# A change to a kernel

A Trainium2 kernel in raw Bass. Each change is traced through the code before it is run; then its result is given, and at the end why.

## The inputs

From the reference program:

~~~python
D_MODEL = 1024
BATCH = 1
SEQ = 512
DEPTH = 1
CHUNK = 128
SGU_HEADS = 8
SGU_HEAD_DIM = D_MODEL // SGU_HEADS
SGU_WIDTH = SGU_HEADS * SGU_HEAD_DIM
POOL_WINDOWS = (2, 4, 8, 16)
POOL_GROUPS = len(POOL_WINDOWS)
POOL_WIDTH = D_MODEL
POOL_GROUP_DIM = POOL_WIDTH // POOL_GROUPS
N_BRANCHES = 2
SPLIT_SGU = 2 * SGU_WIDTH
SPLIT_POOL = SPLIT_SGU + POOL_WIDTH
IN_WIDTH = SPLIT_POOL + N_BRANCHES * D_MODEL
N_EXPERTS = 16
N_EXPERT_GROUPS = 4
EXPERTS_PER_GROUP = N_EXPERTS // N_EXPERT_GROUPS
TOP_K = 2
D_EXPERT = D_MODEL // 2
N_MOD = 6
EPS = 1e-6
kernel_name = 'hybrid_sgu_pool_grouped_moe_adaln'
_drawn_inputs = setup_inputs
def setup_inputs(seed: int = 0) -> dict:
    key = jax.random.key(seed)
    ks = jax.random.split(key, 24)
    f32 = jnp.float32
    nrm = lambda k, shape, s: jax.random.normal(k, shape, f32) * s
    L, D = DEPTH, D_MODEL
    return {
        'x': nrm(ks[0], (BATCH, SEQ, D), 1.0),
        'c': nrm(ks[1], (BATCH, D), 1.0),
        'w_ada': nrm(ks[2], (L, D, N_MOD * D), 0.5 * D ** -0.5),
        'b_ada': nrm(ks[3], (L, N_MOD * D), 0.02),
        'norm_mix_g': 1.0 + nrm(ks[4], (L, D), 0.02),
        'w_in': nrm(ks[5], (L, D, IN_WIDTH), D ** -0.5),
        'v_norm_g': 1.0 + nrm(ks[6], (L, SGU_WIDTH), 0.02),
        'sgu_w': nrm(ks[7], (L, SGU_HEADS, CHUNK, CHUNK), CHUNK ** -0.5),
        'sgu_b': 1.0 + nrm(ks[8], (L, SGU_HEADS, CHUNK), 0.1),
        'pool_w': nrm(ks[9], (L, POOL_GROUPS, POOL_GROUP_DIM, POOL_GROUP_DIM), POOL_GROUP_DIM ** -0.5),
        'pool_scale': 1.0 + nrm(ks[10], (L, POOL_WIDTH), 0.1),
        'w_branch_a': nrm(ks[11], (L, SGU_WIDTH, D), SGU_WIDTH ** -0.5),
        'w_branch_b': nrm(ks[12], (L, POOL_WIDTH, D), POOL_WIDTH ** -0.5),
        'w_out': nrm(ks[13], (L, D, D), D ** -0.5),
        'norm_ffn_g': 1.0 + nrm(ks[14], (L, D), 0.02),
        'router_w': nrm(ks[15], (D, N_EXPERTS), D ** -0.5),
        'router_bias': nrm(ks[16], (N_EXPERTS,), 0.01),
        'w_exp_gate': nrm(ks[17], (L, N_EXPERTS, D, D_EXPERT), D ** -0.5),
        'w_exp_up': nrm(ks[18], (L, N_EXPERTS, D, D_EXPERT), D ** -0.5),
        'w_exp_down': nrm(ks[19], (L, N_EXPERTS, D_EXPERT, D), D_EXPERT ** -0.5),
        'final_norm_g': 1.0 + nrm(ks[20], (D,), 0.02),
    }
def setup_inputs(seed=0):
    import zlib
    import numpy as np
    out = dict(_drawn_inputs(seed))
    spreads = {}
    factors = {'norm_mix_g': 6.159,
     'v_norm_g': 17.753,
     'final_norm_g': 8.116,
     'norm_ffn_g': 8.0,
     'router_bias': 4.248}
    for name, (base, spread) in spreads.items():
        noise = np.random.default_rng([zlib.crc32(name.encode()), seed]).standard_normal(out[name].shape)
        drawn = base * np.exp(spread * noise) if base else spread * noise
        out[name] = jnp.asarray(drawn.astype(out[name].dtype))
    for name, factor in factors.items():
        out[name] = (out[name] * factor).astype(out[name].dtype)
    return out
~~~

## The kernel

This version passes the check below. Parts that the changes do not touch are left out, as marked.

~~~python
from contextlib import ExitStack
import concourse.bass as bass
from concourse import mybir
F32 = mybir.dt.float32
F32R = mybir.dt.float32r
I32 = mybir.dt.int32
ALU = mybir.AluOpType
ACT = mybir.ActivationFunctionType
AX_X = mybir.AxisListType.X
ds = bass.ds
P = 128
SEQ = 512
NT = SEQ // P
D = 1024
ND = D // P
NH = 8
E = 16
# ... lines 18 to 22 left out
CH = 2048
CC = CH // ND
RING_A = 4
RING = 6
V0, U0, P0, G0, O0 = 0, 4, 8, 12, 28
M0 = 32
# ... lines 29 to 35 left out
TILES_MAX = E + 8
LAST_BANK = 2
SKIP = 2048
LEAST = 1.1754943508222875e-38
FIN_X = (4, 5, 6, 8)
def tokens_moe_kernel(nc, A, out):
# ... lines 42 to 56 left out
    with ctx:
        def sb(name, shape, dt=F32):
            return ctx.enter_context(nc.sbuf_tensor(name, shape, dt))
        def sem(name):
            return ctx.enter_context(nc.semaphore(name))
        ps = ctx.enter_context(nc.psum_tensor("ps", [P, 8, 512], F32))
        ident = sb("ident", [P, P])
        ones = sb("ones", [P, P])
        before = sb("before", [P, P])
        signal = sb("signal", [1, RING, E])
        raw = sb("raw", [P, RING, CH])
        wsplit = sb("wsplit", [P, RING, 2, CH], F32R)
        with nc.sbuf_tensor("hT", [P, 2, ND, SEQ], F32R) as hT:
            pass
        hgT = sb("hgT", [P, 2, ND, P], F32R)
        aT = sb("aT", [P, 2, NF, P], F32R)
        aT_last = hgT[:, :, 0:NF, :]
        with nc.sbuf_tensor("below_tail", [P, 3 * D], F32), nc.sbuf_tensor("tail_sel", [P, 2, SEQ], F32R) as tail_sel:
            pass
        with nc.sbuf_tensor("below_sel", [P, 3 * D], F32), nc.sbuf_tensor("sel", [P, NT, P], F32R) as sel:
# ... lines 77 to 82 stand in the diff
        ones_r = sb("ones_r", [P, P], F32R)
        r_mask = sb("r_mask", [P, (NT + 1) * E], F32R)
        router = sb("router", [P, ND, E])
        cols = sb("cols", [P, 48])
        c_silu = sb("c_silu", [P, ND])
        mod_cols = sb("mod_cols", [P, 16])
        gain = sb("gain", [P, ND])
# ... lines 90 to 97 left out
        pos1 = sb("pos1", [P, NT, E])
        info = sb("info", [P, NT, E, 4], F32R)
        base = sb("base", [P, TILES_MAX])
        expert_of = sb("expert_of", [P, 32], I32)
        weights_of = sb("weights_of", [P, 2, TILES_MAX], I32)
        row_w = sb("row_w", [P, TILES_MAX])
        row_dest = sb("row_dest", [P, TILES_MAX], I32)
        tok_idx = sb("tok_idx", [P, 1], I32)
# ... lines 106 to 115 left out
        hf = raw[:, 4:6, :].rearrange("p s (t d) -> p (s t) d", d=D)
# ... lines 117 to 136 left out
        rows_in = sem("rows_in")
        x_in = [sem(f"x_in{t}") for t in range(NT)]
        wnat_in, bsb_in, router_in, bb_in = map(sem, ("wnat_in", "bsb_in", "router_in", "bb_in"))
        bias_in, wpool_in, gff_in, x_again = map(sem, ("bias_in", "wpool_in", "gff_in", "x_again"))
        landed = [sem(f"landed{s}") for s in range(RING)]
        hi_ready, lo_ready, chunk_used, ada_used, ada_step = map(
            sem, ("hi_ready", "lo_ready", "chunk_used", "ada_used", "ada_step"))
        consts, pool_step, causal, cols_t, cols_ready, c_ready = map(
            sem, ("consts", "pool_step", "causal", "cols_t", "cols_ready", "c_ready"))
        maccb_zero, rms_ready, xT_saved = map(sem, ("maccb_zero", "rms_ready", "xT_saved"))
        ws_t, ws_ready, squares, xhat_ready, xT_t, mod_mm, mod_ready, gain_ready = map(
            sem, ("ws_t", "ws_ready", "squares", "xhat_ready", "xT_t", "mod_mm", "mod_ready", "gain_ready"))
        h_aff, h_hi, h_lo = map(sem, ("h_aff", "h_hi", "h_lo"))
        chain, rooted = sem("chain"), sem("rooted")
        v_gelu, v_centred, v_square, v_ready, u_ready = map(
            sem, ("v_gelu", "v_centred", "v_square", "v_ready", "u_ready"))
        s_mm, ya_f, ya_hi, ya_lo = map(sem, ("s_mm", "ya_f", "ya_hi", "ya_lo"))
        z_ready, pooled_ready, mix_mm, yb_hi, yb_lo = map(
            sem, ("z_ready", "pooled_ready", "mix_mm", "yb_hi", "yb_lo"))
        gate_ready, merge_a, merge_t, merge_b, m_hi, m_lo = map(
            sem, ("gate_ready", "merge_a", "merge_t", "merge_b", "m_hi", "m_lo"))
        row_mm, row_ready, o_tile, x2_half = map(sem, ("row_mm", "row_ready", "o_tile", "x2_half"))
# ... lines 159 to 164 stand in the diff
            sem, ("silu_ready", "a_ready", "a_trans", "aT_hi", "aT_lo", "y_ready", "dest_ready", "scattered"))
        gfin_in, fin_x, fin_sq, fin_gain, fin_rms_ready, fin_ready, fin_scaled, out_done = map(
            sem, ("gfin_in", "fin_x", "fin_sq", "fin_gain", "fin_rms_ready", "fin_ready", "fin_scaled", "out_done"))
        y_zero, zero_row, hg_zero, tail_sel_ready, tail_hi, tail_lo, tail_mm = map(
            sem, ("y_zero", "zero_row", "hg_zero", "tail_sel_ready", "tail_hi", "tail_lo", "tail_mm"))
        y_in = [sem(f"y_in{t}") for t in range(NT)]
# ... lines 171 to 186 left out
        r_d3, r_p3, r_sel3, r_m3 = map(te_view, (r_d, r_p, r_sel, r_m))
        r_4, r_4b, r_4c = (small(NT) for _ in range(3))
# ... lines 189 to 194 left out
        sub_ready = sem("sub_ready")
        def mix_hi(act, activation, i):
            for j in range(2):
                m = 2 * (3 - i) + j
                act.wait_ge(mix_mm, 2 * i + j + 1)
                activation(yb[:, 0, m, :], ps[:, 2 * i + j, :], ACT.Copy,
                           scale=cols[:, 24 + m:25 + m]).then_inc(yb_hi, 1)
        def mix_lo(dve, V, i):
            for j in range(2):
                m = 2 * (3 - i) + j
                dve.wait_ge(yb_hi, 2 * i + j + 1)
# ... lines 206 to 211 stand in the diff
                if t >= 2:
                    act.wait_ge(logits_mm, t - 1)
                activation(hfT[:, t % 2, 4 * half:4 * half + 4, :].rearrange("p k m -> p (k m)"),
                           ps[:, 5 * (t % 2) + half, :], ACT.Copy).then_inc(hfT_ready, 1)
        block = ctx.enter_context(nc.Block())
        def split_slot(n):
            if n == M0 - 1:
# ... lines 219 to 221 left out
            return n % 2 if n < M0 else (n - M0 + 2) % RING
        def raw_place(n):
            if n < U0:
                r = V_PLACE[n]
            else:
                r = RAW_V + n if n < G0 else (RAW_O + n - O0 if n >= O0 else None)
            return r % RING_A, 16 * (r // RING_A + 1)
        def wait_reg(engine, semaphore, value, least=1):
            if not isinstance(value, int):
                value = engine.to_reg(value)
            engine.wait_ge(semaphore, least)
            engine.wait_ge(semaphore, value)
        @block.sync
        def _(sp):
# ... lines 236 to 261 left out
            sp.wait_ge(lo_ready, 1)
# ... lines 263 to 267 left out
            sp.wait_ge(lo_ready, 2)
            load_v(3)
            sp.wait_ge(zero_row, 1)
            for t in range(NT):
                sp.dma_start(y_pairs[t].rearrange("p (a n) -> p a n", n=D),
                             wsT.unsqueeze(1).broadcast_to([P, 2, D])).then_inc(y_zero, 16)
            sp.dma_start(wnat.rearrange("p (h j) -> p h j", h=NH),
                         A["sgu_w"][0].rearrange("h i j -> i h j")).then_inc(wnat_in, 16)
            for n in range(U0, G0):
                if n < U0 + 2:
                    sp.wait_ge(ada_used, n - U0 + 7)
                else:
                    sp.wait_ge(lo_ready, n - RING_A + 1)
# ... lines 281 to 288 left out
            with sp.Fori(0, 4) as q:
                for j, (w, c0) in enumerate(((w_in, 3 * D), (w_a, 0), (w_in, 4 * D), (w_b, 0))):
                    wait_reg(sp, lo_ready, q * 4 + (P0 + 1 + j))
                    wait_reg(sp, ada_used, q * 4 + (5 + j))
                    load(j, w[:, :, ds(q * CC + c0, CC)], ND)
                for j in range(4):
                    wait_reg(sp, lo_ready, q * 4 + (G0 + 1 + j))
                    load(j, w_ada[:, :, ds(q * (4 * CC) + (2 * D + j * CC), CC)], ND)
# ... lines 297 to 300 left out
            sp.wait_ge(m_lo, ND)
            sp.dma_start(mx[:, :].rearrange("p (t d) -> p t d", t=NT), x_rows).then_inc(x_again, 16)
            sp.wait_ge(lo_ready, O0 + 1)
            sp.dma_start(gff, A["norm_ffn_g"][0].partition_broadcast(P)).then_inc(gff_in, 16)
            for c in range(2):
                sp.wait_ge(lo_ready, M0 - 1 + c)
                load(c + 2, w_gate[0, :, 4 * c:4 * c + 4, :], 4)
            load(1, w_gate[1, :, 4:8, :], 4)
            for c in range(2):
                sp.wait_ge(lo_ready, M0 + 1 + c)
                load(c + 2, w_up[1, :, 4 * c:4 * c + 4, :], 4)
            for t in range(NT):
                sp.wait_ge(hf_ready, t + 1)
# ... lines 314 to 319 stand in the diff
            for c in range(2):
                sp.wait_ge(lo_ready, M0 + 3 + c)
                load(c + 4, w_down[0, :, 2 * c:2 * c + 2, :], 2)
            def part(i, table, chunks, source):
                new = sp.value_load(weights_of[0:1, 0, ds(table, 1)], min_val=0, max_val=1)
                again = sp.value_load(weights_of[0:1, 1, ds(table, 1)], min_val=0, max_val=1)
                with sp.If(new > 0):
                    for c in chunks:
                        wait_reg(sp, lo_ready, i * 6 + (25 + c))
                        src, k = source(c)
                        load(c, src.rearrange("a p k f -> (a p) k f"), k)
                with sp.If(again > 0):
                    for c in chunks:
                        wait_reg(sp, lo_ready, i * 6 + (25 + c))
                        sp.dma_start(signal[:, c, :], A["router_bias"]).then_inc(landed[c], 16)
            sp.wait_ge(tiles_ready, 1)
            tiles = sp.value_load(expert_of[0:1, 31:32], min_val=0, max_val=7) + E
            with sp.Fori(2, tiles) as i:
# ... lines 338 to 343 left out
            for c in range(2):
                wait_reg(sp, lo_ready, tiles * 6 + (25 + c))
# ... lines 346 to 352 left out
        def _(pool):
# ... lines 354 to 362 left out
            g.iota(tok_i[:, :], pattern=[[P, NT]], base=0, channel_multiplier=1).then_inc(pool_step, 1)
# ... lines 364 to 368 left out
            g.affine_select(out=beats[:, :, :], in_=beats[:, :, :], compare_op=ALU.is_ge, fill=0.0, base=0,
                            pattern=[[-1, EG], [1, EG]], channel_multiplier=0).then_inc(pool_step, 1)
            pool.wait_ge(pool_step, 2)
            g.affine_select(out=beats[:, :, :], in_=beats[:, :, :], compare_op=ALU.is_ge, fill=LEAST, base=0,
                            pattern=[[1, EG], [-1, EG]], channel_multiplier=0)
            g.tensor_copy(iota1[:, :], iota_i[:, :])
# ... lines 375 to 377 left out
            g.affine_select(out=w_ihj, in_=w_ihj, compare_op=ALU.is_ge, fill=0.0, base=0,
                            pattern=[[0, NH], [-1, P]], channel_multiplier=1).then_inc(causal, 1)
            for h in range(NH):
                pool.wait_ge(ya_hi, h + 1)
                g.tensor_tensor(ya[:, 1, h, :], u[:, h, :], ya[:, 0, h, :].bitcast(F32),
                                ALU.subtract).then_inc(ya_lo, 1)
            pool.wait_ge(mix_mm, NH)
            g.memset(macc_b, 0.0).then_inc(maccb_zero, 1)
            pool.wait_ge(maccb_zero, 1)
# ... lines 387 to 393 stand in the diff
            def scatter(j):
                wait_reg(pool, y_ready, j + 1)
                wait_reg(pool, dest_ready, j + 1)
# ... lines 397 to 399 left out
            for c in range(2):
                pool.wait_ge(hi_ready, M0 + c + 1)
                pool.wait_ge(lo_ready, M0 + c)
                g.tensor_tensor(wsplit[:, c + 2, 1, :], raw[:, c + 2, :], wsplit[:, c + 2, 0, :].bitcast(F32),
                                ALU.subtract).then_inc(lo_ready, 1)
            pool.wait_ge(row_ready, 4)
            for t in range(NT - 1):
                pool.wait_ge(hf_scaled, t + 1)
                g.tensor_tensor(hf[:, t, :], hf[:, t, :], shf, ALU.add).then_inc(hf_ready, 1)
            pool.wait_ge(hf_saved, 16 * NT)
# ... lines 410 to 416 stand in the diff
            pool.wait_ge(tiles_ready, 1)
            tiles = pool.value_load(expert_of[0:1, 31:32], min_val=0, max_val=7) + E
# ... lines 419 to 425 stand in the diff
            for t in range(NT):
                pool.wait_ge(y_in[t], 16)
                pool.dma_start(x_tiles[:, t, :], y_pairs[t][:, D:2 * D], accum_op=ALU.add).then_inc(y_in[t], 16)
# ... lines 429 to 433 left out
        def _(act):
            A_ = nc.scalar.activation
            def hi(n, slot, count, used=None):
                act.wait_ge(landed[slot], count)
                if used is not None:
                    act.wait_ge(chunk_used, used)
                A_(wsplit[:, n, 0, :], raw[:, slot, :], ACT.Copy).then_inc(hi_ready, 1)
            def square_root(col, n):
                A_(root[:, 0:n], stats[:, col:col + n], ACT.Sqrt, bias=eps_col[:, 0:1],
# ... lines 443 to 446 left out
            A_(c_silu[:, :], cols[:, 0:ND], ACT.Silu).then_inc(c_ready, 1)
            act.wait_ge(consts, 1)
            root_table(0)
            for t in range(NT):
# ... lines 451 to 453 left out
                A_(raw[:, 5, 0:D], x_tiles[:, t, :], ACT.Square, accum_out=stats[:, t:t + 1]).then_inc(squares, 1)
# ... lines 455 to 457 left out
            for t in range(NT):
                A_(x_tiles[:, t, :], x_tiles[:, t, :], ACT.Copy, scale=stats[:, t:t + 1]).then_inc(xhat_ready, 1)
            act.wait_ge(xT_t, NT)
            for b in range(2):
                A_(xT_late[:, 2 * b:2 * b + 2, :], ps[:, 2 * b:2 * b + 2, :], ACT.Copy).then_inc(xT_saved, 1)
            hi(split_slot(0), *raw_place(0))
            def h_affine(k):
                act.wait_ge(gain_ready, k // 4 + 1)
                x_k = ps[:, 4 + k, :] if k < 4 else xT_late[:, k - 4, :]
                A_(x_k, x_k, ACT.Identity, scale=gain[:, k:k + 1], bias=mod_cols[:, k:k + 1]).then_inc(h_aff, 1)
            def h_high(k):
                x_k = ps[:, 4 + k, :] if k < 4 else xT_late[:, k - 4, :]
                act.wait_ge(h_aff, k + 1)
                A_(hT[:, 0, k, :], x_k, ACT.Copy).then_inc(h_hi, 1)
# ... lines 472 to 484 left out
            for n in range(V0, G0):
# ... lines 486 to 488 left out
                if n < U0 and n % 2:
                    act.wait_ge(chunk_used, n + 1)
# ... lines 491 to 501 left out
                if n == U0 + 1:
                    act.wait_ge(ws_t, 1)
                    act.wait_ge(y_zero, 16 * NT)
                    A_(wsT, ps[:, 6:8, :].rearrange("p b n -> p (b n)"), ACT.Copy).then_inc(ws_ready, 1)
                    act.wait_ge(ws_ready, 1)
                    act.dma_start(bsb, A["sgu_b"][0].rearrange("h i -> (h i)").partition_broadcast(P)).then_inc(bsb_in, 16)
                if U0 <= n < P0:
                    act.wait_ge(chunk_used, n + 1)
                    for m in range(2 * (n - U0), 2 * (n - U0) + 2):
                        if m == 0:
                            act.wait_ge(xT_t, NT)
                        A_(u[:, m, :], ps[:, m, :], ACT.Gelu_apprx_tanh).then_inc(u_ready, 1)
                if n == P0:
                    for h in range(NH):
# ... lines 516 to 518 left out
                        A_(ya[:, 0, h, :], u[:, h, :], ACT.Copy).then_inc(ya_hi, 1)
                if n > P0 + 1:
                    mix_hi(act, A_, n - P0 - 2)
                if n >= P0:
                    i = n - P0
                    act.wait_ge(chunk_used, n + 1)
                    act.wait_ge(ya_lo, NH)
                    act.wait_ge(s_mm, NH)
                    for j in range(2):
                        if i:
                            act.wait_ge(pooled_ready, 2 * i + j - 1)
                        A_(z[j][:, 16:], ps[:, 2 * i + j, :], ACT.Copy).then_inc(z_ready, 1)
            mix_hi(act, A_, 2)
            mix_hi(act, A_, 3)
            with act.Fori(0, 4) as q:
                def hi_next(j):
                    act.wait_ge(landed[(j + 1) % 4], (q * 2 + (RAW_G // 4 + 1 + (2 if j == 3 else 0))) * 16)
                    act.wait_ge(chunk_used, q * 4 + (G0 + j))
                    A_(wsplit[:, (j + 1) % 2, 0, :], raw[:, (j + 1) % 4, :], ACT.Copy).then_inc(hi_ready, 1)
                hi_next(0)
                act.wait_ge(chunk_used, q * 4 + (G0 + 1))
                for b in range(2):
                    A_(sig_a[:, b, :], ps[:, b, :], ACT.Sigmoid).then_inc(gate_ready, 1)
                hi_next(1)
                hi_next(2)
                act.wait_ge(chunk_used, q * 4 + (G0 + 3))
                for b in range(2):
                    A_(sig_b[:, b, :], ps[:, 4 + b, :], ACT.Sigmoid).then_inc(gate_ready, 1)
                hi_next(3)
            act.wait_ge(chunk_used, G0 + 15)
            for k in range(ND):
                act.wait_ge(merge_b, k + 1)
                A_(hT[:, 0, k, :], merged[:, k, :], ACT.Copy).then_inc(m_hi, 1)
            root_table(1)
            for n in range(O0 + 1, O0 + 4):
# ... lines 554 to 559 stand in the diff
                    turned(act, A_, 1)
                act.wait_ge(x2_half, 2 * t + 2)
                A_(hf[:, t, :], x_tiles[:, t, :], ACT.Square, accum_out=stats[:, 24 + t:25 + t]).then_inc(sq2, 1)
# ... lines 563 to 570 stand in the diff
                hi(c + 4, c + 4, 16, M0)
            def rows_hi(j):
                act.wait_ge(hg_t, j + 1)
                A_(hgT[:, 0, :, :].rearrange("p k m -> p (k m)"), ps[:, 2:4, :].rearrange("p b n -> p (b n)"),
                   ACT.Copy).then_inc(hg_hi, 1)
            def silu(i, gate_used):
                act.wait_ge(chunk_used, gate_used)
                act.wait_ge(a_ready, i)
                A_(act_g, ps[:, 0, :], ACT.Silu).then_inc(silu_ready, 1)
            def a_hi(i):
                act.wait_ge(a_trans, i + 1)
                A_(aT[:, 0, :, :].rearrange("p k m -> p (k m)"), ps[:, 4, :], ACT.Copy).then_inc(aT_hi, 1)
            def tile(i, gate_used):
                def hi_c(c):
                    act.wait_ge(landed[c], (i + (2, 2, 3, 3, 2, 2)[c] + (13 if c < 4 else 0)) * 16)
                    act.wait_ge(chunk_used, i * 6 + (31 + c))
                    A_(wsplit[:, c, 0, :], raw[:, c, :], ACT.Copy).then_inc(hi_ready, 1)
                hi_c(0)
                hi_c(1)
                silu(i, gate_used)
                hi_c(2)
                hi_c(3)
                rows_hi(i + 1)
# ... lines 594 to 600 stand in the diff
            tiles = act.value_load(expert_of[0:1, 31:32], min_val=0, max_val=7) + E
            with act.Fori(2, tiles - 1) as i:
                tile(i, i * 6 + 32)
            def last_hi(c):
                act.wait_ge(landed[c], tiles * 16 + 14 * 16)
                act.wait_ge(chunk_used, tiles * 6 + (25 + c))
                A_(wsplit[:, c, 0, :], raw[:, c, :], ACT.Copy).then_inc(hi_ready, 1)
            last_hi(0)
            silu(tiles - 1, tiles * 6 + 26)
            last_hi(1)
            act.wait_ge(a_trans, tiles)
            A_(aT_last[:, 0, :, :].rearrange("p k m -> p (k m)"), ps[:, 4, :], ACT.Copy).then_inc(aT_hi, 1)
            root_table(2)
            act.wait_ge(y_ready, tiles - 1)
            act.wait_ge(chunk_used, tiles * 6 + 28)
            A_(y_hi[0].rearrange("p (b n) -> p b n", b=2), ps[:, 5:7, :], ACT.Copy).then_inc(tail_hi, 1)
            for half in range(2):
                act.wait_ge(y_ready, tiles + half)
                A_(y_hi[1][:, half * 512:half * 512 + 512], ps[:, LAST_BANK + half, :], ACT.Copy).then_inc(tail_hi, 1)
# ... lines 620 to 635 left out
        def _(dve):
            V = nc.vector
            steps = [0]
            def step(ins):
                steps[0] += 1
                ins.then_inc(chain, 1)
            def done():
                dve.wait_ge(chain, steps[0])
            def lo(n, slot):
                V.tensor_tensor(wsplit[:, n, 1, :], raw[:, slot, :], wsplit[:, n, 0, :].bitcast(F32),
                                ALU.subtract).then_inc(lo_ready, 1)
            def lo_n(n, slot):
                dve.wait_ge(hi_ready, n + 1)
                lo(split_slot(n), slot)
# ... lines 650 to 688 left out
            def ada(acc, slot, a):
                for k in range(ND):
                    ins = V.scalar_tensor_tensor(out=acc, in0=raw[:, slot, k * CC:(k + 1) * CC],
# ... lines 692 to 703 left out
            def ada_head(i):
# ... lines 705 to 709 left out
                for k in range(4):
                    w_k, c_k = raw[:, r % RING_A, k * 512:(k + 1) * 512], c_silu[:, 4 * (i % 2) + k:4 * (i % 2) + k + 1]
                    if k == 0 and i % 2 == 0:
                        ins = V.tensor_scalar(acc, w_k, c_k, None, ALU.mult)
                    else:
                        ins = V.scalar_tensor_tensor(out=acc, in0=w_k, scalar=c_k, in1=acc, op0=ALU.mult, op1=ALU.add)
# ... lines 716 to 752 left out
            for n in range(V0, G0):
# ... lines 754 to 784 left out
                if n >= P0:
# ... lines 786 to 789 left out
                    for j in range(2):
                        dve.wait_ge(z_ready, 2 * i + j + 1)
                        src, d, turn = z[j], 1, 0
                        while d < w:
# ... lines 794 to 798 left out
                            src, d, turn = dst, 2 * d, 1 - turn
# ... lines 800 to 815 left out
            def merged_lo(k):
                dve.wait_ge(m_hi, k + 1)
                V.tensor_tensor(hT[:, 1, k, :], merged[:, k, :], hT[:, 0, k, :].bitcast(F32),
                                ALU.subtract).then_inc(m_lo, 1)
            def gate_round(q, last=False):
# ... lines 821 to 829 left out
                dve.wait_ge(chunk_used, q * 4 + (G0 + 2))
# ... lines 831 to 842 left out
                dve.wait_ge(chunk_used, q * 4 + (G0 + 4))
# ... lines 844 to 856 left out
            dve.wait_ge(lo_ready, O0 + 1)
# ... lines 858 to 863 left out
            for b in range(4):
                dve.wait_ge(row_mm, b + 5)
                c = slice((b % 2) * 512, (b % 2) * 512 + 512)
                if b < 2:
                    ins = V.scalar_tensor_tensor(out=gff[:, c], in0=ps[:, b, :], scalar=1.0, in1=gff[:, c],
                                                 op0=ALU.add, op1=ALU.mult)
                else:
                    ins = V.tensor_copy(gf[:, c], ps[:, b, :])
                ins.then_inc(row_ready, 1)
# ... lines 873 to 881 left out
            def normed(t):
                dve.wait_ge(sq2, t + 1)
                root_inverse_1(t)
                V.scalar_tensor_tensor(out=hf[:, t, :], in0=x_tiles[:, t, :], scalar=stats[:, 24 + t:25 + t],
                                       in1=gff, op0=ALU.mult, op1=ALU.mult).then_inc(hf_scaled, 1)
            lo_n(O0 + 3, 3)
            def mixed(t, half):
                if t < NT - 1:
                    dve.wait_ge(o_tile, 2 * t + half + 1)
                else:
                    dve.wait_ge(chunk_used, M0 - 1 + half)
# ... lines 893 to 899 left out
                if t < NT - 1:
                    mixed(t + 1, 0)
                normed(t)
# ... lines 903 to 908 stand in the diff
                                 ALU.add))
            step(V.memset(r_m_all[:, NT * E:], 0.0))
            step(V.tensor_copy(before_r[:, :], before[:, :]))
# ... lines 912 to 915 left out
            te = [P, NT, E]
            dve.wait_ge(logits_mm, NT)
            step(V.tensor_reduce(r_4, lg, AX_X, ALU.max))
            done()
            V.tensor_tensor(r_d3, lg, r_4.unsqueeze(2).broadcast_to(te), ALU.subtract).then_inc(sub_ready, 1)
            dve.wait_ge(expd, 1)
            step(V.tensor_reduce(r_4, r_p3, AX_X, ALU.add))
            done()
            step(V.reciprocal(r_4, r_4))
            done()
            step(V.tensor_tensor(r_p3, r_p3, r_4.unsqueeze(2).broadcast_to(te), ALU.mult))
# ... lines 927 to 930 left out
            def rank(values, n, result):
# ... lines 932 to 939 left out
                step(V.tensor_reduce(result, r_ge[:, 0:n], AX_X, ALU.add))
# ... lines 941 to 948 left out
            step(V.tensor_reduce(r_gs, r_m.rearrange("p (g e) -> p g e", e=EG), AX_X, ALU.add))
            done()
            rank(r_gs.rearrange("p (t g) -> p t g", t=NT), NT, r_gr.rearrange("p (t g) -> p t g", t=NT))
            V.scalar_tensor_tensor(out=r_mask[:, 0:NT * E].rearrange("p (g e) -> p g e", e=EG),
                                   in0=r_gr.unsqueeze(2).broadcast_to(ge3), scalar=1.0, in1=top_g, op0=ALU.is_lt,
                                   op1=ALU.mult).then_inc(mask_ready, 1)
            dve.wait_ge(mask_ready, 1)
            r_on = r_mask[:, 0:NT * E].bitcast(F32)
            r_on3 = te_view(r_on)
# ... lines 958 to 992 stand in the diff
                V.tensor_tensor(hgT[:, 1, :, :].rearrange("p k m -> p (k m)"),
# ... lines 994 to 1006 stand in the diff
            step(V.tensor_tensor(r_x2, r_x, r_x3, ALU.add))
            done()
            step(V.tensor_scalar(r_extra, r_x2[:, 0:1], -1.0 - E, None, ALU.add))
            done()
            step(V.memset(r_x2[:, 0:1], 1.0))
            done()
# ... lines 1013 to 1019 stand in the diff
            step(V.tensor_reduce(r_n, r_le, AX_X, ALU.add))
# ... lines 1021 to 1028 stand in the diff
            step(V.tensor_tensor(r_extra, r_extra, r_cum[:, E - 1:E], ALU.add))
            done()
            step(V.tensor_tensor(r_i, r_i, r_wrap, ALU.add))
            step(V.scalar_tensor_tensor(out=r_n, in0=r_wrap, scalar=-float(E), in1=r_n, op0=ALU.mult, op1=ALU.add))
            done()
            step(V.tensor_tensor(r_i, r_i, r_first, ALU.subtract))
            step(V.tensor_copy(expert_of[:, 0:TILES_MAX], r_n))
            step(V.tensor_tensor(weights_of[:, 1, 1:TILES_MAX], r_n[:, 1:TILES_MAX], r_n[:, 0:TILES_MAX - 1],
                                 ALU.is_equal))
            step(V.tensor_tensor(weights_of[:, 0, 1:TILES_MAX], r_n[:, 1:TILES_MAX], r_n[:, 0:TILES_MAX - 1],
                                 ALU.not_equal))
            done()
# ... lines 1041 to 1047 stand in the diff
                dve.wait_ge(a_trans, i)
                V.tensor_tensor(a_t, ps[:, 1, :], act_g, ALU.mult).then_inc(a_ready, 1)
            def a_lo(i):
                dve.wait_ge(aT_hi, i + 1)
                V.tensor_tensor(aT[:, 1, :, :].rearrange("p k m -> p (k m)"), ps[:, 4, :],
                                aT[:, 0, :, :].rearrange("p k m -> p (k m)").bitcast(F32),
                                ALU.subtract).then_inc(aT_lo, 1)
            def destination(j):
                dve.wait_ge(idx_ready, j + 1)
                dve.wait_ge(scattered, j * 16)
                V.tensor_copy(dest_now[:, :], row_dest[:, ds(j, 1)]).then_inc(dest_ready, 1)
            def results(j, used):
                dve.wait_ge(chunk_used, used)
                dve.wait_ge(idx_ready, j + 1)
                dve.wait_ge(scattered, j * 16)
                V.scalar_tensor_tensor(out=y, in0=ps[:, 5:7, :].rearrange("p b n -> p (b n)"),
                                       scalar=row_w[:, ds(j, 1)], in1=gf, op0=ALU.mult,
# ... lines 1065 to 1088 left out
            tiles = dve.value_load(expert_of[0:1, 31:32], min_val=0, max_val=7) + E
# ... lines 1090 to 1095 left out
            dve.wait_ge(idx_mm, tiles + 1)
            for j in range(2):
                for t in range(NT):
                    ins = V.tensor_scalar(tail_sel[:, j, t * P:(t + 1) * P], iota1[:, :], float(t * P - 1),
                                          tail_tok[:, j:j + 1], ALU.add, ALU.is_equal)
            ins.then_inc(tail_sel_ready, 1)
            dve.wait_ge(hi_ready, tiles * 6 + 31)
            lo(0, 0)
            hidden(tiles - 1, tiles * 6 + 28)
            dve.wait_ge(hi_ready, tiles * 6 + 32)
            lo(1, 1)
            dve.wait_ge(aT_hi, tiles)
            V.tensor_tensor(aT_last[:, 1, :, :].rearrange("p k m -> p (k m)"), ps[:, 4, :],
                            aT_last[:, 0, :, :].rearrange("p k m -> p (k m)").bitcast(F32),
                            ALU.subtract).then_inc(aT_lo, 1)
            dve.wait_ge(chunk_used, tiles * 6 + 30)
# ... lines 1112 to 1115 left out
            V.tensor_tensor(y_lo[0], y_53, y_hi[0].bitcast(F32), ALU.subtract).then_inc(tail_lo, 1)
            for half in range(2):
                c = slice(half * 512, half * 512 + 512)
                dve.wait_ge(chunk_used, tiles * 6 + (31 + half))
# ... lines 1120 to 1123 left out
                V.tensor_tensor(y_lo[1][:, c], ps[:, LAST_BANK + half, :], y_hi[1][:, c].bitcast(F32),
                                ALU.subtract).then_inc(tail_lo, 1)
# ... lines 1126 to 1154 left out
        def _(pe):
            def three(out, w_hi, w_lo, m_hi_, m_lo_, first, last):
                nc.tensor.matmul(out, w_hi, m_hi_, start=first, stop=False)
                nc.tensor.matmul(out, w_hi, m_lo_, start=False, stop=False)
                return nc.tensor.matmul(out, w_lo, m_hi_, start=False, stop=last)
# ... lines 1160 to 1179 left out
            def wblock(s, part, k, width):
                return wsplit[:, s, part, k * width:(k + 1) * width]
            def v_chunk(n, tokens, used):
                s, half, kh = split_slot(n), n % 2, n // 2
                pe.wait_ge(lo_ready, n + 1)
                for t in tokens:
                    for k in range(4):
                        kk = 4 * kh + k
# ... lines 1188 to 1194 left out
            def by_feature(s, moving, bank):
                for m in range(2):
                    for k in range(ND):
                        col = k * CC + m * P
# ... lines 1199 to 1234 left out
            def mix(i):
# ... lines 1236 to 1238 left out
                for dj in range(2):
                    for k in range(2):
                        col = (2 * g + k) * 256 + dj * P
# ... lines 1242 to 1244 left out
            for n in range(P0, G0):
                pe.wait_ge(lo_ready, n + 1)
# ... lines 1247 to 1253 left out
            with pe.Fori(0, 4) as q:
                for j in range(4):
                    pe.wait_ge(lo_ready, q * 4 + (G0 + j + 1))
# ... lines 1257 to 1261 left out
            def out_tile(n, t):
                s, half, kh = split_slot(n), (n - O0) % 2, (n - O0) // 2
                for k in range(4):
                    kk = 4 * kh + k
# ... lines 1266 to 1269 left out
            pe.wait_ge(merge_a, ND)
            for b in range(4):
                row(b, b)
            pe.wait_ge(lo_ready, O0 + 1)
            pe.wait_ge(m_lo, 4)
            pe.wait_ge(merge_b, ND)
# ... lines 1276 to 1281 left out
            mm.then_inc(chunk_used, 1)
            pe.wait_ge(lo_ready, O0 + 2)
# ... lines 1284 to 1286 left out
            mm.then_inc(chunk_used, 1)
            pe.wait_ge(lo_ready, O0 + 3)
            pe.wait_ge(m_lo, ND)
            for t in range(NT):
                mm = out_tile(O0 + 2, t)
                mm.then_inc(o_tile if t < NT - 1 else chunk_used, 1)
                if t == 0:
                    pe.wait_ge(lo_ready, O0 + 4)
                mm = out_tile(O0 + 3, t)
                mm.then_inc(o_tile if t < NT - 1 else chunk_used, 1)
# ... lines 1297 to 1304 left out
            def turn_normed(t):
                pe.wait_ge(hf_ready, t + 1)
# ... lines 1307 to 1310 left out
                for k in range(ND):
                    mm = nc.tensor.transpose(ps[:, 5 * (t % 2) + k // 4, (k % 4) * P:(k % 4 + 1) * P],
                                             hf[:, t, k * P:(k + 1) * P], ident[:, :])
# ... lines 1314 to 1322 left out
            pe.wait_ge(mask_ready, 1)
            nc.tensor.matmul(ps[:, 2, 0:(NT + 1) * E], before_r[:, :], r_mask[:, :], start=True, stop=False)
            for t in range(1, NT + 1):
                mm = nc.tensor.matmul(ps[:, 2, t * E:(NT + 1) * E], ones_r[:, :], r_mask[:, 0:(NT + 1 - t) * E],
# ... lines 1327 to 1341 stand in the diff
                                             hg[:, k * P:(k + 1) * P], ident[:, :])
                mm.then_inc(hg_t, 1)
            def gate_up(i, first_chunk, slot0):
                pe.wait_ge(hg_lo, i + 1)
                for c in range(4):
                    pe.wait_ge(lo_ready, first_chunk + (c + 1))
                    for k in range(4):
                        kk = 4 * (c % 2) + k
                        mm = three(ps[:, c // 2, :], hgT[:, 0, kk, :], hgT[:, 1, kk, :],
                                   wblock(slot0 + c, 0, k, 512), wblock(slot0 + c, 1, k, 512), kk == 0, kk == ND - 1)
                    mm.then_inc(chunk_used, 1)
            def down(i, first_chunk, slot0=4, bank=5, between=None):
# ... lines 1354 to 1356 left out
                for c in range(2):
                    pe.wait_ge(lo_ready, first_chunk + (c + 1))
                    for k in range(2):
                        for half in range(2):
                            w = 2 * k + half
                            mm = three(ps[:, bank + half, :], aT[:, 0, 2 * c + k, :], aT[:, 1, 2 * c + k, :],
                                       wblock(slot0 + c, 0, w, 512), wblock(slot0 + c, 1, w, 512),
                                       c == 0 and k == 0, c == 1 and k == 1)
                    mm.then_inc(chunk_used, 1)
                    if c == 0 and between:
                        between()
            def turn_hidden(i):
                pe.wait_ge(a_ready, i + 1)
                pe.wait_ge(aT_lo, i)
                for k in range(NF):
                    mm = nc.tensor.transpose(ps[:, 4, k * P:(k + 1) * P], a_t[:, k * P:(k + 1) * P], ident[:, :])
# ... lines 1373 to 1382 stand in the diff
            turn_hidden(0)
            def tile(i, e2):
                gate_up(i, i * 6 + 30, 0)
                index(i + 2, e2)
                turn(i + 1)
# ... lines 1388 to 1390 left out
            tiles = pe.value_load(expert_of[0:1, 31:32], min_val=0, max_val=7) + E
            with pe.Fori(2, tiles - 1) as i:
                tile(i, expert_ahead(i))
            gate_up(tiles - 1, tiles * 6 + 24, 0)
            down(tiles - 2, tiles * 6 + 28, between=lambda: turn_hidden(tiles - 1))
            pe.wait_ge(aT_lo, tiles)
            pe.wait_ge(lo_ready, tiles * 6 + 32)
            for half in range(2):
# ... lines 1399 to 1403 left out
                mm.then_inc(chunk_used, 1)
# ... lines 1405 to 1412 left out
            pe.wait_ge(idx_ready, tiles + 1)
# ... lines 1414 to 1439 left out
~~~

## The check

Each version is built for the chip and then run in the instruction-level simulator with its race detector on. The run must end, and the outputs must be finite and agree with the reference within bounds. A version can fail by a data race, a semaphore race, a deadlock, NaN or inf, wrong values, a read of memory that it has not written, or a refusal by the build. The simulator fills memory that was never written with NaN and refuses most reads of bytes that still belong to an earlier tile.

## Change 1, to the kernel above

~~~diff
--- before.py
+++ after.py
@@ -77,6 +77,8 @@
             pass
         work = sb("work", [P, 5 * D])
         mx = sb("mx", [P, NT * D])
+        with nc.sbuf_tensor("sel_first", [P, NT, P], F32R) as sel_first:
+            pass
         tmp = sb("tmp", [P, 2 * D])
         iota1 = sb("iota1", [P, P])
         before_r = sb("before_r", [P, P], F32R)
@@ -159,6 +161,8 @@
         sq2, hf_scaled, hf_ready, hf_saved, hf_t, hfT_ready, logits_mm, expd, mask_ready, pos_mm, tiles_ready = map(
             sem, ("sq2", "hf_scaled", "hf_ready", "hf_saved", "hf_t", "hfT_ready", "logits_mm", "expd", "mask_ready",
                   "pos_mm", "tiles_ready"))
+        hs_hi, hs_lo, row0_mm, row0_hi, row0_lo, info_ready = map(
+            sem, ("hs_hi", "hs_lo", "row0_mm", "row0_hi", "row0_lo", "info_ready"))
         sel_ready, idx_mm, idx_ready, gathered, hg_t, hg_hi, hg_lo = map(
             sem, ("sel_ready", "idx_mm", "idx_ready", "gathered", "hg_t", "hg_hi", "hg_lo"))
         silu_ready, a_ready, a_trans, aT_hi, aT_lo, y_ready, dest_ready, scattered = map(
@@ -206,6 +210,8 @@
                 V.scalar_tensor_tensor(out=yb[:, 1, m, :], in0=ps[:, 2 * i + j, :], scalar=cols[:, 24 + m:25 + m],
                                        in1=yb[:, 0, m, :].bitcast(F32), op0=ALU.mult,
                                        op1=ALU.subtract).then_inc(yb_lo, 1)
+        def hf_part(t, part):
+            return wsplit[:, 1 - t // 2, part, (t % 2) * D:(t % 2 + 1) * D]
         def turned(act, activation, t):
             for half in range(2):
                 act.wait_ge(hf_t, 2 * t + half + 1)
@@ -314,6 +320,7 @@
                 sp.dma_start(hf_out[:, t, :], hf[:, t, :]).then_inc(hf_saved, 16)
             sp.wait_ge(hf_saved, 16 * NT)
             sp.wait_ge(hf_t, 2 * NT)
+            sp.wait_ge(hs_lo, NT)
             for c in range(2):
                 load(c + 4, w_up[0, :, 4 * c:4 * c + 4, :], 4)
             load(0, w_gate[1, :, 0:4, :], 4)
@@ -387,7 +394,8 @@
             pool.dma_start(macc_b[0:1, :], A["b_ada"][:, 2 * D:6 * D]).then_inc(bb_in, 16)
             def gather(j):
                 wait_reg(pool, idx_ready, j + 1)
-                wait_reg(pool, hg_t, j, 0)
+                if not isinstance(j, int) or j > 1:
+                    wait_reg(pool, hg_t, j)
                 g.indirect_dma_start(out=hg, out_offset=None, in_=hf_dram,
                                      in_offset=bass.IndirectOffsetOnAxis(ap=tok_idx[:, 0:1], axis=0),
                                      bounds_check=SEQ - 1, oob_is_err=False).then_inc(gathered, 16)
@@ -410,7 +418,7 @@
             pool.wait_ge(logits_mm, NT)
             g.memset(hg, 0.0).then_inc(hg_zero, 1)
             pool.wait_ge(hg_zero, 1)
-            for j in range(4):
+            for j in range(1, 4):
                 gather(j)
             pool.wait_ge(y_zero, 16 * NT)
             scatter(0)
@@ -419,7 +427,7 @@
             with pool.Fori(2, tiles - 1) as i:
                 gather(i + 2)
                 scatter(i - 1)
-            wait_reg(pool, gathered, tiles * 16 + 16)
+            wait_reg(pool, gathered, tiles * 16)
             wait_reg(pool, scattered, tiles * 16 - 32)
             for t in range(NT):
                 pool.dma_start(x_tiles[:, t, :], y_pairs[t][:, 0:D], accum_op=ALU.add).then_inc(y_in[t], 16)
@@ -554,6 +562,10 @@
                 hi(split_slot(n), *raw_place(n), min(n - 1, O0 + 1))
             for c in range(2):
                 hi(c + 2, c + 2, 16 * (RAW_O // 4 + 2), G0 + 16)
+            def rows_split(t):
+                act.wait_ge(hf_ready, t + 1)
+                act.wait_ge(chunk_used, O0 + 2 if t < 2 else M0 - 1)
+                A_(hf_part(t, 0), hf[:, t, :], ACT.Copy).then_inc(hs_hi, 1)
             for t in range(NT):
                 if t == NT - 1:
                     turned(act, A_, 0)
@@ -563,8 +575,11 @@
                 act.wait_ge(sq2, t + 1)
                 A_(root[:, t:t + 1], stats[:, 24 + t:25 + t], ACT.Sqrt, bias=eps_col[:, 0:1],
                    scale=1.0 / D).then_inc(rooted, 1)
-            for t in range(2, NT):
-                turned(act, A_, t)
+                if t:
+                    rows_split(t - 1)
+            turned(act, A_, 2)
+            rows_split(NT - 1)
+            turned(act, A_, 3)
             act.wait_ge(sub_ready, 1)
             A_(r_p, r_d, ACT.Exp).then_inc(expd, 1)
             for c in range(2):
@@ -594,7 +609,11 @@
                 hi_c(4)
                 hi_c(5)
                 a_hi(i)
-            rows_hi(0)
+            for half in range(2):
+                act.wait_ge(row0_mm, 2 * half + 1)
+                A_(hgT[:, 0, 4 * half:4 * half + 4, :].rearrange("p k m -> p (k m)"), ps[:, 2 + half, :],
+                   ACT.Copy).then_inc(hg_hi if half else row0_hi, 1)
+            act.wait_ge(hg_t, 1)
             tile(0, M0 + 2)
             tile(1, 6 + 32)
             act.wait_ge(tiles_ready, 1)
@@ -903,6 +922,10 @@
             dve.wait_ge(hf_scaled, NT)
             dve.wait_ge(hf_ready, NT - 1)
             V.tensor_tensor(hf[:, NT - 1, :], hf[:, NT - 1, :], shf, ALU.add).then_inc(hf_ready, 1)
+            for t in range(NT):
+                dve.wait_ge(hs_hi, t + 1)
+                V.tensor_tensor(hf_part(t, 1), hf[:, t, :], hf_part(t, 0).bitcast(F32),
+                                ALU.subtract).then_inc(hs_lo, 1)
             dve.wait_ge(consts, 2)
             step(V.tensor_scalar(r_4c, tok_f[:, :], 2.0, float(-SKIP), ALU.mult, ALU.add))
             step(V.tensor_scalar(info[:, :, :, 0], tok_f[:, :].unsqueeze(2).broadcast_to([P, NT, E]), float(-SKIP), None,
@@ -958,35 +981,43 @@
             step(V.tensor_tensor(r_p, r_p, r_on, ALU.mult))
             step(V.tensor_tensor(r_d3, r_on3, iota1[:, 0:E].unsqueeze(1).broadcast_to(te), ALU.mult))
             done()
-            step(V.tensor_reduce(r_4, r_p3, AX_X, ALU.add))
-            step(V.tensor_reduce(r_4b, r_d3, AX_X, ALU.max))
-            done()
-            step(V.reciprocal(r_4, r_4))
-            step(V.tensor_tensor(r_d3, r_d3, r_4b.unsqueeze(2).broadcast_to(te), ALU.is_equal))
-            done()
-            step(V.tensor_tensor(r_p3, r_p3, r_4.unsqueeze(2).broadcast_to(te), ALU.mult))
-            step(V.tensor_tensor(info[:, :, :, 3], r_d3, r_4c.unsqueeze(2).broadcast_to(te), ALU.add))
-            done()
-            step(V.tensor_copy(info[:, :, :, 1], r_p3))
-            done()
-            step(V.tensor_tensor(info[:, :, :, 2], r_p3, info[:, :, :, 1].bitcast(F32), ALU.subtract))
             dve.wait_ge(pos_mm, 1)
             step(V.scalar_tensor_tensor(out=pos1[:, :, :], in0=ps[:, 2, 0:NT * E].rearrange("p (t e) -> p t e", t=NT),
                                         scalar=1.0, in1=r_on3, op0=ALU.add, op1=ALU.mult))
             step(V.tensor_copy(r_cnt, ps[:, 2, NT * E:NT * E + E]))
             done()
+            for t in range(NT):
+                ins = V.tensor_scalar(sel_first[:, t, :], iota1[:, :], base[:, 0:1], pos1[:, t, 0:1],
+                                      ALU.add, ALU.is_equal)
+            ins.then_inc(sel_ready, 1)
+            step(V.tensor_reduce(r_4, r_p3, AX_X, ALU.add))
+            step(V.tensor_reduce(r_4b, r_d3, AX_X, ALU.max))
+            done()
+            step(V.reciprocal(r_4, r_4))
+            step(V.tensor_tensor(r_d3, r_d3, r_4b.unsqueeze(2).broadcast_to(te), ALU.is_equal))
+            done()
+            step(V.tensor_tensor(r_p3, r_p3, r_4.unsqueeze(2).broadcast_to(te), ALU.mult))
+            step(V.tensor_tensor(info[:, :, :, 3], r_d3, r_4c.unsqueeze(2).broadcast_to(te), ALU.add))
+            done()
+            step(V.tensor_copy(info[:, :, :, 1], r_p3))
+            done()
+            V.tensor_tensor(info[:, :, :, 2], r_p3, info[:, :, :, 1].bitcast(F32),
+                            ALU.subtract).then_inc(info_ready, 1)
             def select(j, e):
-                dve.wait_ge(idx_mm, j)
+                if not isinstance(j, int) or j > 1:
+                    dve.wait_ge(idx_mm, j)
                 for t in range(NT):
                     ins = V.tensor_scalar(sel[:, t, :], iota1[:, :], base[:, ds(j, 1)], pos1[:, t, ds(e, 1)],
                                           ALU.add, ALU.is_equal)
                 ins.then_inc(sel_ready, 1)
             def indices(j):
                 dve.wait_ge(idx_mm, j + 1)
-                dve.wait_ge(gathered, j * 16)
-                V.tensor_scalar(tok_idx[:, :], ps[:, 7, 0:1], float(SKIP), None, ALU.add)
-                V.tensor_reduce(row_w[:, ds(j, 1)], ps[:, 7, 1:3], AX_X, ALU.add)
-                V.tensor_scalar(row_dest[:, ds(j, 1)], ps[:, 7, 3:4], float(SKIP), None,
+                col = 4 if isinstance(j, int) and j == 1 else 0
+                if not isinstance(j, int) or j > 1:
+                    dve.wait_ge(gathered, j * 16 - 16)
+                V.tensor_scalar(tok_idx[:, :], ps[:, 7, col:col + 1], float(SKIP), None, ALU.add)
+                V.tensor_reduce(row_w[:, ds(j, 1)], ps[:, 7, col + 1:col + 3], AX_X, ALU.add)
+                V.tensor_scalar(row_dest[:, ds(j, 1)], ps[:, 7, col + 3:col + 4], float(SKIP), None,
                                 ALU.add).then_inc(idx_ready, 1)
             def rows_lo(j):
                 dve.wait_ge(hg_hi, j + 1)
@@ -994,13 +1025,18 @@
                                 ps[:, 2:4, :].rearrange("p b n -> p (b n)"),
                                 hgT[:, 0, :, :].rearrange("p k m -> p (k m)").bitcast(F32),
                                 ALU.subtract).then_inc(hg_lo, 1)
-            select(0, 0)
+            def first_rows_lo(half):
+                dve.wait_ge(hg_t if half else row0_mm, 1 if half else 2)
+                V.tensor_copy(hgT[:, 1, 4 * half:4 * half + 4, :].rearrange("p k m -> p (k m)"),
+                              ps[:, 5 + half, :]).then_inc(hg_lo if half else row0_lo, 1)
+            select(1, 1)
+            first_rows_lo(0)
+            lo_n(M0 + 2, 4)
+            first_rows_lo(1)
             step(V.tensor_scalar(r_x, r_cnt, float(P), None, ALU.is_gt))
             step(V.tensor_scalar(r_x2, r_cnt, float(2 * P), None, ALU.is_gt))
             step(V.tensor_scalar(r_x3, r_cnt, float(3 * P), None, ALU.is_gt))
             done()
-            indices(0)
-            select(1, 1)
             step(V.tensor_tensor(r_x, r_x, r_x2, ALU.add))
             step(V.tensor_scalar(r_x3, r_x3, 1.0, None, ALU.add))
             done()
@@ -1013,7 +1049,6 @@
             step(V.tensor_tensor_scan(r_cum, ones[:, 0:E], r_x2, 0.0, ALU.mult, ALU.add))
             done()
             ie = [P, TILES_MAX, E]
-            lo_n(M0 + 2, 4)
             step(V.tensor_tensor(r_le, iota1[:, 0:TILES_MAX].unsqueeze(2).broadcast_to(ie),
                                  r_cum.unsqueeze(1).broadcast_to(ie), ALU.is_gt))
             done()
@@ -1021,8 +1056,9 @@
             done()
             step(V.tensor_tensor(r_le, r_le, r_cum.unsqueeze(1).broadcast_to(ie), ALU.mult))
             done()
+            indices(0)
             indices(1)
-            rows_lo(0)
+            lo_n(M0 + 3, 5)
             step(V.tensor_reduce(r_first, r_le, AX_X, ALU.max))
             step(V.tensor_scalar(r_wrap, r_n, float(E), None, ALU.is_ge))
             step(V.tensor_scalar(r_i, iota1[:, 0:TILES_MAX], -1.0, None, ALU.add))
@@ -1041,7 +1077,6 @@
             step(V.tensor_scalar(base[:, 2:TILES_MAX], r_i[:, 2:TILES_MAX], float(P), None, ALU.mult))
             V.tensor_copy(expert_of[:, 31:32], r_extra).then_inc(tiles_ready, 1)
             dve.wait_ge(tiles_ready, 1)
-            lo_n(M0 + 3, 5)
             def hidden(i, up_used):
                 dve.wait_ge(silu_ready, i + 1)
                 dve.wait_ge(chunk_used, up_used)
@@ -1327,15 +1362,20 @@
                                       start=False, stop=(t == NT))
             mm.then_inc(pos_mm, 1)
             def index(j, e):
+                first = isinstance(j, int) and j == 0
+                col = 4 if isinstance(j, int) and j == 1 else 0
                 pe.wait_ge(sel_ready, j + 1)
-                pe.wait_ge(idx_ready, j)
+                if not isinstance(j, int) or j > 1:
+                    pe.wait_ge(idx_ready, j)
+                else:
+                    pe.wait_ge(info_ready, 1)
                 for t in range(NT):
-                    mm = nc.tensor.matmul(ps[:, 7, 0:4], sel[:, t, :],
+                    mm = nc.tensor.matmul(ps[:, 7, col:col + 4], (sel_first if first else sel)[:, t, :],
                                           info[:, t, ds(e, 1), :].rearrange("p a n -> p (a n)"),
                                           start=(t == 0), stop=(t == NT - 1))
                 mm.then_inc(idx_mm, 1)
             def turn(j):
-                pe.wait_ge(gathered, j * 16 + 16)
+                pe.wait_ge(gathered, j * 16)
                 pe.wait_ge(hg_lo, j)
                 for k in range(ND):
                     mm = nc.tensor.transpose(ps[:, 2 + k // 4, (k % 4) * P:(k % 4 + 1) * P],
@@ -1373,10 +1413,31 @@
                 mm.then_inc(a_trans, 1)
             def expert_ahead(i):
                 return pe.value_load(expert_of[0:1, ds(i + 2, 1)], min_val=0, max_val=E - 1)
-            index(0, 0)
-            index(1, 1)
-            turn(0)
-            gate_up(0, M0, 2)
+            def first_rows(half):
+                for part in range(2):
+                    for k in range(4 * half, 4 * half + 4):
+                        for t in range(NT):
+                            mm = nc.tensor.matmul(ps[:, (2, 5)[part] + half, (k % 4) * P:(k % 4 + 1) * P],
+                                                  hf_part(t, part)[:, k * P:(k + 1) * P], sel_first[:, t, :],
+                                                  start=(t == 0), stop=(t == NT - 1))
+                    mm.then_inc(hg_t if half and part else row0_mm, 1)
+            pe.wait_ge(sel_ready, 1)
+            pe.wait_ge(hs_lo, NT)
+            first_rows(0)
+            first_rows(1)
+            for c in range(4):
+                half = c % 2
+                pe.wait_ge(hg_hi if half else row0_hi, 1)
+                pe.wait_ge(hg_lo if half else row0_lo, 1)
+                pe.wait_ge(lo_ready, M0 + c + 1)
+                for k in range(4):
+                    kk = 4 * half + k
+                    mm = three(ps[:, c // 2, :], hgT[:, 0, kk, :], hgT[:, 1, kk, :],
+                               wblock(2 + c, 0, k, 512), wblock(2 + c, 1, k, 512), kk == 0, kk == ND - 1)
+                mm.then_inc(chunk_used, 1)
+                if c == 0:
+                    index(0, 0)
+                    index(1, 1)
             pe.wait_ge(tiles_ready, 1)
             index(2, expert_ahead(0))
             turn(1)
~~~

### Trace

1. The hunks in order.
   - SBUF: `sel_first` [P, NT, P] F32R, opened and closed just before `tmp`, so it lies on `tmp`'s first 2 KiB.
   - Six new semaphores; `hf_part`, a view of `wsplit` slots 1 and 0.
   - sync: `sp.wait_ge(hs_lo, NT)` before the loads into raw 4 and 5.
   - pool: gathers start at j=1; the `hg_t` wait and the final `gathered` count change.
   - scalar: `rows_split` inside the norm loop; tile 0's `rows_hi(0)` becomes two half copies from banks 2 and 3.
   - vector: four `hs_lo` subtracts; `sel_first` writes moved up; `info_ready`; `indices` with column 4 of bank 7 for j=1; `first_rows_lo`; moved `lo_n` and `indices`.
   - tensor: `index` without the `idx_ready` wait for j=1; `turn` waits one gather less; `first_rows` into banks 2, 3, 5, 6; the c loop holds index(0) and index(1).

2. Do the `hf_part` writes land on live weights? Tiles 0 and 1 use slot 1, and 2 and 3 slot 0, each 2*1024 = CH wide. O0+1 sits in slot 1 and is done at chunk_used 30 = O0+2; O0+2 sits in slot 0 and is done at 31 = M0-1. `act.wait_ge(chunk_used, O0 + 2 if t < 2 else M0 - 1)` matches. The next overwrite of slots 0 and 1 is `hi_c(0)` of tile 0, after `act.wait_ge(hg_t, 1)`, and hg_t's first increment is on the last `first_rows` matmul, so the PE reads are over. Where split_slot puts O0+3 is left out.

3. Can `rows_split` stall the engines? At t=1 it needs hf_ready 1, which Pool gives after hf_scaled 1; at t=3 `rows_split(2)` needs hf_ready 3 and chunk_used 31, which PE's tile 3 of O0+2 gives. `rows_split(3)` needs hf_ready 4, from the vector add after normed(3), whose root precedes it on ACT. The vector loop then waits hs_hi 4, behind `turned(2)`, which needs hf_t 6 and logits_mm 1; the printed PE lines ask nothing of hs_lo before `first_rows`. No cycle shows.

4. Is `hf` (raw 4:6) overwritten under the new readers? `sp.wait_ge(hs_lo, NT)` precedes load(4) and load(5), and each hs_lo follows its hs_hi. Both readers are covered.

5. `sel_first` on `tmp`: its writes come after `done()` and its last read is index(0). Which names live in `tmp` is in left-out lines, so nothing is concluded. `base[:, 0:1]` likewise has its writer in unseen lines, and the old select(0, 0) read it too.

6. `first_rows` counts: row0_mm becomes 1 (bank 2), 2 (bank 5), 3 (bank 3), then hg_t 1 (bank 6). ACT waits 1 and 3; vector waits row0_mm 2 and hg_t 1. No reader shares a bank with the part being written. Operands are F32R on both sides, lhsT being [token, feature] and the moving one-hot [token, row], so the result is [feature, row], the layout of hgT. Each start=True follows a closed group, so clearing the bank's bits loses nothing.

7. The c loop: c=0 needs row0_hi, row0_lo and lo_ready 33; c=1 needs hg_hi and hg_lo; c=2 needs lo_ready 35 from `lo_n(M0 + 2, 4)`; c=3 needs 36 from `lo_n(M0 + 3, 5)`, placed after indices(1), which needs idx_mm 2, issued after c=0. No cycle. Bank 2 was read for pos1 and r_cnt before `done()` and sel_ready 1.

8. Gathers: j=1,2,3, then 4 to tiles, give tiles*16. indices(j) waits 16(j-1); turn(1) waits 16 and turn(j) j*16. gather(1) waits idx_ready 2; gather(2) waits hg_t 2, which is turn(1). The final `tiles * 16` is exact. hg is zeroed, under hg_zero, before gather(1).

9. Is `info` complete before index(0)? Columns 0, 1 and 3 are steps with `done()` after them, and column 2 carries info_ready, for which PE waits. That holds.

10. Bank 7. index(0) writes columns 0:4, increments idx_mm to 1, and index(1) follows at once: `if not isinstance(j, int) or j > 1: pe.wait_ge(idx_ready, j)` is skipped for j=1, and `info_ready` 1 is already met. Its only other wait is sel_ready 2, which vector gave with select(1, 1) long before. On vector, indices(0) does `dve.wait_ge(idx_mm, j + 1)`, that is 1, then `V.tensor_scalar(tok_idx[:, :], ps[:, 7, col:col + 1], ...)`, the first of three reads that cover bank 7 columns 0 to 3. Does anything hold index(1) until that read ends, or the read until index(1) ends? idx_mm 1 comes from index(0) alone; idx_ready is no longer waited on; the `gathered` wait is skipped for j ≤ 1.
   - The columns 0:4 and 4:8 are disjoint, so no value is overwritten. The bank is the same, on all 128 partitions. The Trainium skill's PSUM page states that a TensorE write and a VectorE read in one bank and quadrant collide even at disjoint columns, and that the guard must be by bank.
   - So index(1)'s four matmuls and the three reads of indices(0) are unordered in one bank.

11. How close are they in time? PE reaches index(1) after the twelve matmuls of c=0, which follow hg_t. Vector, after hg_t, does `first_rows_lo(1)` and roughly a dozen chained small steps before indices(0). PE may well be through with index(1) by then, so actual overlap is not certain; only the missing order is.

12. `tok_idx` is written by indices(0) and again by indices(1), with idx_mm 2 as the only wait between; the old chain through the gather is gone. Both are on vector, whose queue is strict FIFO, and the only gather reader waits idx_ready 2, so the value is that of j=1. The Trainium skill does not say that a write after a write there needs a semaphore; this stays a small doubt.

13. Next uses: index(2) waits idx_ready 2, which covers both reads of bank 7; select(2) waits idx_mm 2; turn(1) waits hg_lo 1, and PE has already waited row0_hi and hg_hi, so banks 2 and 3 are free. down(0) into banks 5 and 6 follows row0_lo and hg_lo. Nothing further there.

14. Weighing: counts, slots and layouts agree, and wrong values or deadlock are not indicated. The one unclosed place is bank 7, where the idx_ready wait was dropped and a column offset took its place though the hazard is per bank. The `tok_idx` rewrite ranks below it. If the detector judges only overlapping bytes, or only real overlap in time, the accesses in bank 7 would pass; judged by missing order on a bank, they would be reported as a race. The forecast is a data race in bank 7, with considerable doubt.

Verdict before the run: it fails with a data race (chance of passing: 45 in 100).

### Result

The version failed with a data race.

~~~text
PsumBankConflict: PSUM bank conflict (core 0): DVE READ(ps) and the earlier PE WRITE(ps) both use PSUM bank 7, partitions 0-31, and nothing orders them: the earlier instruction is PE instruction #1802 and engine DVE is only synchronized with PE instructions through #1798.
Prior Instruction I-3768 :  PE Matmult out=[dt.float32@ps_set+3588:[[4096, 128], [1, 4]]] in=[dt.float32r@info_set+196:[[256, 128], [1, 4]], dt.float32r@sel_set+384:[[512, 128], [1, 128]]] start_tensor_calc=False stop_tensor_calc=True tile_size=(128, 128) tile_position=(0, 0)  update:S[idx_mm]++1
Current Instruction I-2017 : DVE TensorScalarPtr wait:S[idx_mm]>=1 out=[dt.int32@tok_idx_set:[[1, 128], [1, 1]]] in=[dt.float32@ps_set+3584:[[4096, 128], [1, 1]], 2048] op0=AluOpType.add reverse0=False op1=AluOpType.bypass reverse1=False apply_transpose=False is_tensor_scalar_addr=False is_scalar_tensor_tensor=False is_tensor_tensor_scan=False negate_second_output=False 
~~~

## Trying a fix

Step 10 found this fault. The write at `ps_set+3588` (7*512+4) with `info_set+196` is `index(1, 1)`'s last matmul, #1802; the read at 3584 is `indices(0)`'s first, synchronized through #1798. The read must wait for `idx_mm` 2. Step 12's unused `tok_idx` write goes too.

~~~diff
--- before.py
+++ after.py
@@ -1012,9 +1012,10 @@
                 ins.then_inc(sel_ready, 1)
             def indices(j):
-                dve.wait_ge(idx_mm, j + 1)
+                dve.wait_ge(idx_mm, 2 if isinstance(j, int) and j < 2 else j + 1)
                 col = 4 if isinstance(j, int) and j == 1 else 0
                 if not isinstance(j, int) or j > 1:
                     dve.wait_ge(gathered, j * 16 - 16)
-                V.tensor_scalar(tok_idx[:, :], ps[:, 7, col:col + 1], float(SKIP), None, ALU.add)
+                if not isinstance(j, int) or j > 0:
+                    V.tensor_scalar(tok_idx[:, :], ps[:, 7, col:col + 1], float(SKIP), None, ALU.add)
                 V.tensor_reduce(row_w[:, ds(j, 1)], ps[:, 7, col + 1:col + 3], AX_X, ALU.add)
                 V.tensor_scalar(row_dest[:, ds(j, 1)], ps[:, 7, col + 3:col + 4], float(SKIP), None,
~~~

Both sets of reads now follow `index(1, 1)`, and `index(2)` waits for `idx_ready` 2, so bank 7 is closed on both sides. `index(1, 1)` needs only `sel_ready` 2 and `info_ready`, both given before `indices(0)`, and c=0 needs no later vector step, so no cycle arises. `gather(1)` still finds its own `tok_idx`. The remaining risk is a hidden fault around `sel_first` on `tmp`, whose other users are left out. Chance of passing: 84 in 100.

The patched version passed the check.

The pass confirms that ordering the reads of `indices(0)` behind `index(1, 1)` cures the bank 7 race, and that it brings no cycle; the patched version was not run on a chip. "The read must wait for `idx_mm` 2" is too strong: `index(1, 1)` could wait for `idx_ready` 1 instead. Skipping the `tok_idx` write was not tested alone.

## Why change 1 failed

Two engines may not use one PSUM bank and quadrant at the same time, even at disjoint columns: the Trainium skill's PSUM page says that the hardware does not arbitrate. Before the change, `pe.wait_ge(idx_ready, j)` held `index(1, 1)` until `indices(0)` had read.

The same page says that colliding reads mostly return wrong data, so the values can be wrong on a chip whenever the two overlap; how often they would was not measured.

The trace in hindsight. The forecast before the run was right. Step 10 decided it and holds: the skipped `idx_ready` wait, the lone `idx_mm` 1, and two column ranges in one bank. The result settles the doubt in steps 11 and 14: the report rests on missing order within a bank, so neither shared bytes nor proven overlap was needed. Step 12's rewrite of `tok_idx` is not in the message. The patched version no longer has it, since `indices(0)` skips that write; no run shows whether it alone would have been refused. Step 5 left what lies in `tmp` to unseen lines, and step 2 left the slot of O0+3 unseen.

To carry over. When a change drops a wait between accesses of PSUM by two different engines and gives them different columns instead, check whether they still share a bank and quadrant: the order must hold per bank and quadrant, not per column.
